# Deferring the expert-weight list and reworking the final-gain broadcast around the routing tail

A Trainium2 kernel in Tile, reviewed for correctness before it was run.

## The reference

~~~python
import math
import jax, jax.numpy as jnp
from jax import lax
import numpy as np
D_MODEL = 1024
BATCH = 1
SEQ = 1024
DEPTH = 1
MIX_WIDTH = D_MODEL
ATTN_WIDTH = MIX_WIDTH // 2
POOL_WIDTH = MIX_WIDTH - ATTN_WIDTH
N_DIFF_HEADS = 4
DIFF_HEAD_DIM = ATTN_WIDTH // (2 * N_DIFF_HEADS)
DIFF_VALUE_DIM = 2 * DIFF_HEAD_DIM
ROT_DIM = DIFF_HEAD_DIM // 4
ROPE_THETA = 500000.0
Q_BLOCK = 128
POOL_WINDOWS = (2, 4, 8, 16)
N_POOL_GROUPS = len(POOL_WINDOWS)
POOL_GROUP_DIM = POOL_WIDTH // N_POOL_GROUPS
IN_COLS = 3 * ATTN_WIDTH + POOL_WIDTH
N_EXPERT_GROUPS = 4
EXPERTS_PER_GROUP = 8
N_EXPERTS = N_EXPERT_GROUPS * EXPERTS_PER_GROUP
TOP_K_IN_GROUP = 2
D_EXPERT = D_MODEL // 2
MOE_BLOCK = 128
RMS_EPS = 1e-6
N_MOD = 6
kernel_name = "hybrid_diffattn_pool_hmoe_encoder"
def rms_norm(x, g):
    xf = x.astype(jnp.float32)
    y = xf * lax.rsqrt(jnp.mean(xf * xf, axis=-1, keepdims=True) + RMS_EPS)
    return (y * g.astype(jnp.float32)).astype(x.dtype)
def lambda_init_for(layer_idx):
    return 0.8 - 0.6 * math.exp(-0.3 * layer_idx)
def rope_tables(seq_len):
    pos = jnp.arange(seq_len, dtype=jnp.float32)
    inv_freq = ROPE_THETA ** (-jnp.arange(0, ROT_DIM, 2, dtype=jnp.float32) / ROT_DIM)
    ang = pos[:, None] * inv_freq[None, :]
    return jnp.cos(ang), jnp.sin(ang)
def apply_partial_rope(t, cos, sin):
    half = ROT_DIM // 2
    cs = cos[None, :, None, None, :].astype(t.dtype)
    sn = sin[None, :, None, None, :].astype(t.dtype)
    t1 = t[..., :half]
    t2 = t[..., half:ROT_DIM]
    return jnp.concatenate([t1 * cs - t2 * sn, t2 * cs + t1 * sn, t[..., ROT_DIM:]], axis=-1)
def diff_attention(q, k, v, lam, subln_g, lambda_init):
    B, S = q.shape[0], q.shape[1]
    cos, sin = rope_tables(S)
    q = apply_partial_rope(q, cos, sin) * (DIFF_HEAD_DIM ** -0.5)
    k = apply_partial_rope(k, cos, sin)
    nqb = S // Q_BLOCK
    qb = q.reshape(B, nqb, Q_BLOCK, N_DIFF_HEADS, 2, DIFF_HEAD_DIM).transpose(1, 0, 3, 4, 2, 5)
    kt = k.transpose(0, 2, 3, 1, 4)
    vt = v.transpose(0, 2, 1, 3)
    def block(qblk):
        s = jnp.einsum('bhcqd,bhckd->bhcqk', qblk, kt).astype(jnp.float32)
        a = jax.nn.softmax(s, axis=-1)
        w = a[:, :, 0] - lam * a[:, :, 1]
        return jnp.einsum('bhqk,bhkv->bhqv', w.astype(vt.dtype), vt)
    o = lax.map(block, qb)
    o = o.transpose(1, 0, 3, 2, 4).reshape(B, S, N_DIFF_HEADS, DIFF_VALUE_DIM)
    o = rms_norm(o, subln_g) * (1.0 - lambda_init)
    return o.reshape(B, S, N_DIFF_HEADS * DIFF_VALUE_DIM)
def multiscale_pool(u, w_pool, pool_scale):
    B, S = u.shape[0], u.shape[1]
    uf = u.astype(jnp.float32)
    cs = jnp.concatenate([jnp.zeros_like(uf[:, :1]), jnp.cumsum(uf, axis=1)], axis=1)
    pos = jnp.arange(S)
    outs = []
    for g, w in enumerate(POOL_WINDOWS):
        left = w // 2
        right = w - 1 - left
        lo = jnp.clip(pos - left, 0, S)
        hi = jnp.clip(pos + right + 1, 0, S)
        cnt = (hi - lo).astype(jnp.float32)
        mean = (cs[:, hi, g] - cs[:, lo, g]) / cnt[None, :, None]
        outs.append(mean - uf[:, :, g])
    d = jnp.stack(outs, axis=2).astype(u.dtype)
    y = jnp.einsum('bsgc,gcd->bsgd', d, w_pool) * pool_scale
    return y.reshape(B, S, N_POOL_GROUPS * POOL_GROUP_DIM)
def grouped_expert_ffn(xt, flat_e, flat_tok, flat_w, w_gate, w_up, w_down):
    N, D = xt.shape
    NK = flat_e.shape[0]
    order = jnp.argsort(flat_e)
    sorted_e = flat_e[order]
    counts = jax.ops.segment_sum(jnp.ones((NK,), jnp.int32), flat_e, num_segments=N_EXPERTS)
    starts = jnp.cumsum(counts) - counts
    padded = ((counts + MOE_BLOCK - 1) // MOE_BLOCK) * MOE_BLOCK
    pad_ends = jnp.cumsum(padded)
    pad_starts = pad_ends - padded
    rank = jnp.arange(NK, dtype=jnp.int32) - starts[sorted_e]
    dest = pad_starts[sorted_e] + rank
    n_blocks = -(-NK // MOE_BLOCK) + N_EXPERTS
    P = n_blocks * MOE_BLOCK
    row_tok = jnp.full((P,), N, jnp.int32).at[dest].set(flat_tok[order])
    row_w = jnp.zeros((P,), jnp.float32).at[dest].set(flat_w[order])
    block_e = jnp.minimum(
        jnp.searchsorted(pad_ends, jnp.arange(n_blocks, dtype=jnp.int32) * MOE_BLOCK, side='right'),
        N_EXPERTS - 1).astype(jnp.int32)
    x_pad = jnp.concatenate([xt, jnp.zeros((1, D), xt.dtype)], axis=0)
    xb = x_pad[row_tok].reshape(n_blocks, MOE_BLOCK, D)
    def expert_block(args):
        xblk, e = args
        hid = jax.nn.silu(xblk @ w_gate[e]) * (xblk @ w_up[e])
        return hid @ w_down[e]
    yb = lax.map(expert_block, (xb, block_e)).reshape(P, D)
    y = jnp.zeros((N + 1, D), jnp.float32).at[row_tok].add(yb.astype(jnp.float32) * row_w[:, None])
    return y[:N].astype(xt.dtype)
def hierarchical_moe(h, w_rg, b_rg, w_re, b_re, w_gate, w_up, w_down):
    B, S, D = h.shape
    N = B * S
    xt = h.reshape(N, D)
    g_logits = (xt @ w_rg).astype(jnp.float32) + b_rg.astype(jnp.float32)
    g_prob = jax.nn.softmax(g_logits, axis=-1)
    _, g_idx = lax.top_k(g_logits, 1)
    g_sel = g_idx[:, 0]
    tok = jnp.arange(N)
    g_p = g_prob[tok, g_sel]
    e_logits = ((xt @ w_re).astype(jnp.float32) + b_re.astype(jnp.float32)).reshape(N, N_EXPERT_GROUPS, EXPERTS_PER_GROUP)
    e_in = e_logits[tok, g_sel]
    e_prob = jax.nn.softmax(e_in, axis=-1)
    top_p, top_i = lax.top_k(e_prob, TOP_K_IN_GROUP)
    top_p = top_p / jnp.sum(top_p, axis=-1, keepdims=True)
    weights = g_p[:, None] * top_p
    expert_id = (g_sel[:, None] * EXPERTS_PER_GROUP + top_i).astype(jnp.int32)
    flat_tok = jnp.repeat(jnp.arange(N, dtype=jnp.int32), TOP_K_IN_GROUP)
    y = grouped_expert_ffn(xt, expert_id.reshape(-1), flat_tok, weights.reshape(-1), w_gate, w_up, w_down)
    return y.reshape(B, S, D)
def setup_inputs(seed: int = 0) -> dict:
    key = jax.random.key(seed)
    ks = jax.random.split(key, 24)
    f32 = jnp.float32
    D = D_MODEL
    nrm = lambda k, shape, s: jax.random.normal(k, shape, f32) * s
    return {
        "x": nrm(ks[0], (BATCH, SEQ, D), 1.0),
        "c": nrm(ks[1], (BATCH, D), 1.0),
        "w_ada": nrm(ks[2], (DEPTH, D, N_MOD * D), 0.3 * D ** -0.5),
        "b_ada": nrm(ks[3], (DEPTH, N_MOD * D), 0.02),
        "norm1_g": 1.0 + nrm(ks[4], (DEPTH, D), 0.02),
        "w_in": nrm(ks[5], (DEPTH, D, IN_COLS), D ** -0.5),
        "lambda_q1": nrm(ks[6], (DEPTH, DIFF_HEAD_DIM), 0.1),
        "lambda_k1": nrm(ks[7], (DEPTH, DIFF_HEAD_DIM), 0.1),
        "lambda_q2": nrm(ks[8], (DEPTH, DIFF_HEAD_DIM), 0.1),
        "lambda_k2": nrm(ks[9], (DEPTH, DIFF_HEAD_DIM), 0.1),
        "subln_g": 1.0 + nrm(ks[10], (DEPTH, DIFF_VALUE_DIM), 0.02),
        "w_pool": nrm(ks[11], (DEPTH, N_POOL_GROUPS, POOL_GROUP_DIM, POOL_GROUP_DIM), POOL_GROUP_DIM ** -0.5),
        "pool_scale": 1.0 + nrm(ks[12], (DEPTH, N_POOL_GROUPS, POOL_GROUP_DIM), 0.1),
        "w_out": nrm(ks[13], (DEPTH, MIX_WIDTH, D), MIX_WIDTH ** -0.5),
        "norm2_g": 1.0 + nrm(ks[14], (DEPTH, D), 0.02),
        "w_router_group": nrm(ks[15], (DEPTH, D, N_EXPERT_GROUPS), D ** -0.5),
        "b_router_group": nrm(ks[16], (DEPTH, N_EXPERT_GROUPS), 0.01),
        "w_router_expert": nrm(ks[17], (DEPTH, D, N_EXPERTS), D ** -0.5),
        "b_router_expert": nrm(ks[18], (DEPTH, N_EXPERTS), 0.01),
        "w_gate": nrm(ks[19], (DEPTH, N_EXPERTS, D, D_EXPERT), D ** -0.5),
        "w_up": nrm(ks[20], (DEPTH, N_EXPERTS, D, D_EXPERT), D ** -0.5),
        "w_down": nrm(ks[21], (DEPTH, N_EXPERTS, D_EXPERT, D), D_EXPERT ** -0.5),
        "final_g": 1.0 + nrm(ks[22], (D,), 0.02),
    }
def reference(x, c, w_ada, b_ada, norm1_g, w_in, lambda_q1, lambda_k1, lambda_q2, lambda_k2,
              subln_g, w_pool, pool_scale, w_out, norm2_g, w_router_group, b_router_group,
              w_router_expert, b_router_expert, w_gate, w_up, w_down, final_g):
    B, S, D = x.shape
    A = ATTN_WIDTH
    for l in range(DEPTH):
        lambda_init = lambda_init_for(l)
        mod = jax.nn.silu(c) @ w_ada[l] + b_ada[l]
        sh1, sc1, g1, sh2, sc2, g2 = jnp.split(mod, N_MOD, axis=-1)
        h = rms_norm(x, norm1_g[l]) * (1.0 + sc1[:, None]) + sh1[:, None]
        z = h @ w_in[l]
        q = z[..., :A].reshape(B, S, N_DIFF_HEADS, 2, DIFF_HEAD_DIM)
        k = z[..., A:2 * A].reshape(B, S, N_DIFF_HEADS, 2, DIFF_HEAD_DIM)
        v = z[..., 2 * A:3 * A].reshape(B, S, N_DIFF_HEADS, DIFF_VALUE_DIM)
        u = z[..., 3 * A:].reshape(B, S, N_POOL_GROUPS, POOL_GROUP_DIM)
        lam = (jnp.exp(jnp.sum(lambda_q1[l].astype(jnp.float32) * lambda_k1[l].astype(jnp.float32)))
               - jnp.exp(jnp.sum(lambda_q2[l].astype(jnp.float32) * lambda_k2[l].astype(jnp.float32)))
               + lambda_init)
        a_out = diff_attention(q, k, v, lam, subln_g[l], lambda_init)
        p_out = multiscale_pool(u, w_pool[l], pool_scale[l])
        mix = jnp.concatenate([a_out, p_out], axis=-1) @ w_out[l]
        x = x + g1[:, None] * mix
        h = rms_norm(x, norm2_g[l]) * (1.0 + sc2[:, None]) + sh2[:, None]
        y = hierarchical_moe(h, w_router_group[l], b_router_group[l], w_router_expert[l],
                             b_router_expert[l], w_gate[l], w_up[l], w_down[l])
        x = x + g2[:, None] * y
    return rms_norm(x, final_g)
_drawn_inputs = setup_inputs
def setup_inputs(seed=0):
    import zlib
    import numpy as np
    out = dict(_drawn_inputs(seed))
    spreads = {}
    factors = {'norm1_g': 8.0,
     'lambda_q1': 64.0,
     'lambda_k1': 64.0,
     'lambda_q2': 8.0,
     'lambda_k2': 64.0,
     'subln_g': 8.0,
     'pool_scale': 4.745,
     'norm2_g': 8.0,
     'b_router_group': 8.0,
     'b_router_expert': 8.0,
     'final_g': 8.075}
    for name, (base, spread) in spreads.items():
        noise = np.random.default_rng([zlib.crc32(name.encode()), seed]).standard_normal(out[name].shape)
        drawn = base * np.exp(spread * noise) if base else spread * noise
        out[name] = __import__('jax').numpy.asarray(drawn.astype(out[name].dtype))
    for name, factor in factors.items():
        out[name] = (out[name] * factor).astype(out[name].dtype)
    return out
~~~

## The kernel before

This version passed the check below.

Parts that the change does not touch are left out, as marked.

~~~python
from contextlib import ExitStack
import numpy as np
import concourse.bass as bass
import concourse.tile as tile
from concourse import mybir
from concourse._compat import with_exitstack
F32 = mybir.dt.float32
F32R = mybir.dt.float32r
BF16 = mybir.dt.bfloat16
I32 = mybir.dt.int32
AF = mybir.ActivationFunctionType
OP = mybir.AluOpType
AX = mybir.AxisListType
PSUM = bass.MemoryType.PSUM
P = 128
D = 1024
S = 1024
T = S // P
KD = D // P
NH = 4
NE = 32
DE = 512
KF = DE // P
EPS = 1e-6
WINDOWS = (2, 4, 8, 16)
PAD = 8
NSLAB = 50
LAM0 = 0.8 - 0.6
FAR = 4096.0
LAM_MAX = 1e30
TINY = 2.0 ** -45
SQ_MAX = float(np.finfo(np.float32).max) * TINY ** 2
LOAD = 28
AHEAD = 4
ORDER = ["qr", "kr", "v0", "q0", "k0", "u3", "v1", "u2", "q1", "k1", "u1", "q2", "k2", "u0", "v2", "v3"]
ROT = 16
START = 12
STEP = "S0 T0 P0 d1 x1 H0 M0 O L C D0 X0 S1 T1 P1 H1 M1 o Q"
LOADS = {n: 1 for n in range(20, 30)}
FILL = range(33, 41)
LOAD_RATE = 2
BATCH = [0, 0, 0, 1, 1, 2, 2, 2]
PLAN = {3: "r0 r0", 4: "r0 v0", 5: "k0 r1", 6: "p0 r1 r1", 7: "v1 k1"}
LAST = "p1 w10 r2 n7 r2 r2 k2 w4 c0 p2"
EARLY = {4: 6, 5: 2, 6: 4, 7: 6}
ROWS = [5, 8, 11, 13]
MODS = {0: 1, 1: 2, 2: 2, **{m: 3 for m in range(3, 12)}}
WO = 7
STACK = (9, 10, 14)
FIRST = (16 - START) // 2
ML = 6
WARM = {3: 4, 4: 4, 5: 4, 6: 4}
WARM1 = 8
DOWN = 4
WQ = 5
YN = 2
PIN = True
HTJ = 2
X_AT = {5: 0, 6: 1, 9: 2, 10: 3}
X_AT0 = {8: 0, 9: 1, 10: 2, 11: 3}
@with_exitstack
def block_kernel(ctx: ExitStack, tc: tile.TileContext, A):
    nc = tc.nc
    cst = ctx.enter_context(tc.tile_pool(name="cst", bufs=1))
    small = ctx.enter_context(tc.tile_pool(name="small", bufs=3))
    big = ctx.enter_context(tc.tile_pool(name="big", bufs=NSLAB))
    dram = ctx.enter_context(tc.tile_pool(name="dram", bufs=1, space=bass.MemoryType.DRAM))
    class Pinned:
        def __init__(self, eng):
            self.eng = eng
        def __getattr__(self, op):
            def run(*args, **kw):
                ins = getattr(self.eng, op)(*args, **kw)
                return tc.keep_in_program_order(ins) if self.eng.engine in pins else ins
            return run
    pins = set()
    EN = [e.engine for e in (nc.tensor, nc.vector, nc.scalar, nc.gpsimd)]
    pe, dve, act, pool = (Pinned(e) for e in (nc.tensor, nc.vector, nc.scalar, nc.gpsimd))
    def slab(name, shape=(1024,), dt=F32):
        n = int(np.prod(shape))
        t = big.tile([P, 1024], dt, name=name, tag="s")[:, :n]
        if len(shape) == 2:
            t = t.rearrange("p (a b) -> p a b", a=shape[0])
        elif len(shape) == 3:
            t = t.rearrange("p (a b c) -> p a b c", a=shape[0], b=shape[1])
        return t
    def sm(name, shape, dt=F32, bufs=None):
        return small.tile([P, *shape], dt, name=name, tag=name, bufs=bufs)
    def dma(dst, src):
        tc.keep_in_program_order(nc.sync.dma_start(dst, src))
    def act_dma(dst, src):
        tc.keep_in_program_order(nc.scalar.dma_start(dst, src))
    def pool_dma(dst, src):
        tc.keep_in_program_order(nc.gpsimd.dma_start(dst, src))
    def f(ap):
        return ap.bitcast(F32)
    def split(src, hi, lo, eng=None):
        act.activation(hi, src, AF.Copy)
        if eng is pool:
            pool_tt(lo, src, f(hi), OP.subtract)
# ... lines 101 to 108 left out
    mhalf = cst.tile([P, 8], F32, name="mhalf")
# ... lines 110 to 114 left out
    def bcast_row(dst, src, n):
        dma(dst, bass.AP(tensor=src.tensor, offset=src.offset, ap=[[0, P], [1, n]]))
    cols = cst.tile([P, 88], F32, name="cols")
    dma(cols, A["cols"])
    bsc, bsh, n1g = (cols[:, 8 * i:8 * i + 8] for i in range(1, 4))
    b4 = cols[:, 48:80].rearrange("p (c k) -> p c k", c=4)
    n2g = cols[:, 40:48]
    subg = cols[:, 32:33]
    fg = cols[:, 0:8]
    pscale = cols[:, 33:37]
    br = cst.tile([1, 36], F32, name="br")
    dma(br, A["b_r"])
    xt = []
    for k in range(KD):
        t = slab(f"xt{k}")
        dma(t, A["xT"][k])
        xt.append(t)
    ident = cst.tile([P, P], F32, name="ident")
    jp = slab("jp", (P,))
    pool.iota(jp, pattern=[[1, P]], base=0, channel_multiplier=-1, allow_small_or_imprecise_dtypes=True)
    dve.tensor_scalar(ident, jp, 0.0, None, op0=OP.is_equal)
    tri = cst.tile([P, P], BF16, name="tri")
    dve.tensor_scalar(tri, jp, 0.0, None, op0=OP.is_gt)
    one = cst.tile([P, 1], F32, name="one")
    dve.memset(one, 1.0)
    ones = one.to_broadcast([P, P])
    one_b = cst.tile([P, 1], BF16, name="one_b")
    dve.memset(one_b, 1.0)
    ones_b = one_b.to_broadcast([P, P])
    slots = cst.tile([P, P], F32, name="slots")
    pool.iota(slots, pattern=[[1, P]], base=0, channel_multiplier=0, allow_small_or_imprecise_dtypes=True)
    desc = cst.tile([P, 8], F32, name="desc")
    pool.iota(desc, pattern=[[-1, 8]], base=8, channel_multiplier=0, allow_small_or_imprecise_dtypes=True)
    bounds = cst.tile([P, 7], F32, name="bounds")
    pool.iota(bounds, pattern=[[P, 7]], base=P, channel_multiplier=0, allow_small_or_imprecise_dtypes=True)
    tok1 = cst.tile([P, T, 2, 2], F32, name="tok1")
    for k in range(2):
        pool.iota(tok1[:, :, k, 0], pattern=[[P, T]], base=-int(FAR), channel_multiplier=1,
                       allow_small_or_imprecise_dtypes=True)
        pool.iota(tok1[:, :, k, 1], pattern=[[2 * P, T]], base=k - int(FAR), channel_multiplier=2,
                       allow_small_or_imprecise_dtypes=True)
    wr = cst.tile([P, KD, 36], F32, name="wr")
    qd = dram.tile([2, 4, P, S], F32, name="qd")
    kd = dram.tile([2, 4, P, S], F32, name="kd")
    vd = dram.tile([NH, 2, P, S], F32, name="vd")
    mxd = dram.tile([2, 2, 2, P, 2, 512], F32, name="mxd")
    wod = dram.tile([KD, 2, P, D], F32, name="wod")
    rowd = dram.tile([4, D], F32, name="rowd")
    x2d = dram.tile([S, D], F32, name="x2d")
    yd = dram.tile([2 * S, D], F32, name="yd")
    xnd = dram.tile([S, D], F32, name="xnd")
    mvd = dram.tile([T, P, 2, 3, NE], F32, name="mvd")
    ix2 = cst.tile([P, 2, NE], I32, name="ix2")
    tlast = cst.tile([P, 1], F32, name="tlast")
    LV = cst.tile([P, NE], F32, name="LV")
    ix = cst.tile([P, 2, NE], I32, name="ix")
# ... lines 171 to 175 left out
    RW = {}
    def w_next():
        g = len(RW)
        if g < len(seq):
            e, i = seq[g]
            RW[e, i] = slab(f"we{e}_{i}")
            dma(RW[e, i], A["w_exp"][e, i])
    def gather(dst, col):
        pool.indirect_dma_start(
            out=dst, out_offset=None, in_=xnd,
            in_offset=bass.IndirectOffsetOnAxis(ap=col, axis=0), bounds_check=S - 1, oob_is_err=False)
    SC = []
    def scatter(src, col):
        s = pool.indirect_dma_start(
            out=yd, out_offset=bass.IndirectOffsetOnAxis(ap=col, axis=0), in_=src, in_offset=None,
            bounds_check=2 * S - 1, oob_is_err=False)
        for o in SC:
            tc.declare_no_dep(s.ins, o.ins, reason="each row is written once")
        SC.append(s)
    RINGS = {}
    def ring(name, n, shape=(1024,), dt=F32):
        r = RINGS.setdefault(name, [[], 0])
        if len(r[0]) < n:
            r[0].append(slab(f"{name}{len(r[0])}", shape, dt))
        r[1] += 1
        return r[0][(r[1] - 1) % n]
    def we_split(e, i):
        if i < 8 + DOWN:
            w = RW[e, i]
            hi, lo = ring("wh", WQ, dt=F32R), ring("wl", WQ, dt=F32R)
            split(w, hi, lo)
            RW[e, i] = hi, lo
    with tc.tile_pool(name="ps0", bufs=2, space=PSUM) as psum, tc.tile_pool(name="ps1", bufs=2, space=PSUM) as psum1, \
            tc.tile_pool(name="ps2", bufs=2, space=PSUM) as psum2:
        def shaped(t, shape):
            t = t[:, :int(np.prod(shape))]
            return t.rearrange("p (a b) -> p a b", a=shape[0]) if len(shape) == 2 else t
        def pt(name, shape=(1024,)):
            return shaped(psum.tile([P, 1024], F32, name=name, tag="p"), shape)
        def pw(name, shape):
            return shaped(psum1.tile([P, 512], F32, name=name, tag="w"), shape)
        def po(name, shape):
            return shaped(psum2.tile([P, 512], F32, name=name, tag="o"), shape)
        pins.update(EN)
        def rows(p, c):
            for k in range(8):
                pe.matmul(p[:, k * P:(k + 1) * P], c[:, k:k + 1].to_broadcast([P, P]), ident, start=True, stop=True)
            return p
        wsp = {}
        def w_load(m):
            w = slab(f"win{m}", (KD, P))
            dma(w, A["w_in"][m])
            wsp[m] = w
        def w_split(m, eng=None):
            w = wsp[m]
            hi, lo = slab(f"wih{m}", (KD, P), F32R), slab(f"wil{m}", (KD, P), F32R)
            split(w, hi, lo, eng)
            wsp[m] = hi, lo
        gs, sh = (cst.tile([P, 8], F32, name=n) for n in ("gs", "sh"))
        cB = slab("cB")
        pcB = rows(pt("pcB"), cols[:, 80:88])
        WA = {}
        def wa_load(k):
            for i in range(2):
                WA[k, i] = slab(f"wt{i}_{k}")
                dma(WA[k, i], A["w_ada"][i, k])
        def wa_sum(k, i):
            w = WA.pop((k, i))
            dve.scalar_tensor_tensor(w, w, 1.0, cB, op0=OP.mult, op1=OP.mult, accum_out=(gs, sh)[i][:, k:k + 1])
        def wa_add(k):
            for c, b, g in ((gs, bsc, n1g[:, k:k + 1]), (sh, bsh, 1.0)):
                c = c[:, k:k + 1]
                act.activation(c, c, AF.Identity, bias=b[:, k:k + 1], scale=g)
        dve.scalar_tensor_tensor(bsc, bsc, 1.0, n1g, op0=OP.add, op1=OP.mult)
        wa_load(0)
# ... lines 251 to 256 left out
        for k in range(KD):
            sq = slab(f"sq{k}") if k else ssq
            act.activation(sq, xt[k], AF.Square)
            if k:
                dve.tensor_tensor(ssq, ssq, sq, op=OP.add)
        act.activation(cB, pcB, AF.Silu)
        pwarm = po("pwarm", (512,))
        def warm(x, n):
            for _ in range(n):
                pe.matmul(pwarm[:, 0:P], ident, x[:, 0:P], start=True, stop=True)
        for k, n in WARM.items():
            warm(xt[k], n)
        pss = pw("pss", (T,))
        for t in range(T):
            pe.matmul(pss[:, t:t + 1], ssq[:, t * P:(t + 1) * P], one, start=True, stop=True)
        wa_sum(0, 0)
        r8 = sm("xr8", (T,))
        rsqrt(r8, pss, T, 1.0 / D, "xr")
        wa_sum(0, 1)
        warm(xt[0], WARM1)
        prs = rows(pt("prs"), r8)
        rstd = slab("rstd")
        wa_sum(1, 0)
        w_split(0)
        wa_add(0)
        wa_sum(1, 1)
        act.activation(rstd, prs, AF.Copy)
        wa_add(1)
        hh, hl = [], []
        def norm1(k):
            dve.tensor_tensor(xt[k], xt[k], rstd, op=OP.mult)
        def norm1_high(k):
            hh.append(slab(f"hh{k}", dt=F32R))
            act.activation(hh[k], xt[k], AF.Identity, bias=sh[:, k:k + 1], scale=gs[:, k:k + 1])
        def norm1_rest(k):
            act.activation(xt[k], xt[k], AF.Identity, bias=sh[:, k:k + 1], scale=gs[:, k:k + 1])
        def norm1_low(k):
            hl.append(slab(f"hl{k}", dt=F32R))
            dve.tensor_tensor(hl[k], xt[k], f(hh[k]), op=OP.subtract)
        rope_c, rope_s = slab("rope_c"), slab("rope_s")
# ... lines 297 to 299 left out
        PZ, PF = {}, {}
        def project(m, h, ks, parts=(0, 1)):
            hi, lo = wsp[m]
            if m not in PZ:
                p = pt("pz_" + ORDER[m]) if m != 2 else None
                PZ[m] = [pw(f"pz_{ORDER[m]}_{i}", (512,)) if p is None else p[:, i * 512:(i + 1) * 512] for i in range(2)]
                PF[m] = p
            cs = slice(h * 512, (h + 1) * 512)
# ... lines 308 to 314 left out
        def pool_mix(g, pz):
            w = WINDOWS[g]
            cur = u = slab(f"ub{g}")
            act.activation(u, pz, AF.Copy)
            ends = sm("ends", (2, 16 + PAD))
            pool.memset(ends, 0.0)
# ... lines 321 to 392 left out
        mcol = cst.tile([P, 4, 8], F32, name="mcol")
# ... lines 394 to 430 left out
        RC = {}
        def router_weights():
            ws = slab("ws", (KD + 1, 36))
            wsum, ws = ws[:, KD], ws[:, 0:KD]
            RC["bias"] = cst.tile([P, 36], F32, name="rbias")
# ... lines 436 to 445 left out
        ST = {}
# ... lines 447 to 463 left out
        Y8 = cst.tile([P, NH, T], F32, name="Y8")
        PS, PO = {}, {}
        its = [(h, i) for h in range(NH) for i in range(T)]
        N = len(its)
# ... lines 468 to 547 left out
        def roots(h):
# ... lines 549 to 554 left out
            later.append(roots_out(h, r0, ss, y8))
        def roots_out(h, r0, ss, y8):
            yield
            dve.tensor_tensor(y8, y8, r0, op=OP.mult)
# ... lines 559 to 638 left out
        for m, nm in enumerate(ORDER):
# ... lines 640 to 667 left out
            if m == 3:
# ... lines 669 to 671 left out
                lams = cst.tile([P, 4], F32, name="lams")
                nlam = lams[:, 3:4]
                subg8 = cst.tile([P, 1], F32, name="subg8")
# ... lines 675 to 697 left out
        PARTS = [[4, 5, 6, 7], [0], [1], [2], [3]]
# ... lines 699 to 716 left out
        OP_ = {}
# ... lines 718 to 757 left out
        RK = cst.tile([P, T, 2], F32, name="RK")
        cums = cst.tile([P, T + 1, NE], BF16, name="cums")
# ... lines 760 to 763 left out
        RS = cst.tile([P, T], F32, name="RS")
        def flip(t, h):
# ... lines 766 to 768 left out
            for b in range(4):
                k = 4 * h + b
                pe.transpose(p[:, b], X2[t][:, k * P:(k + 1) * P], ident)
            act.activation(HT2[t][:, 4 * h:4 * h + 4], p, AF.Copy)
        def norm2(t):
            sq = XN[t] = slab(f"xn{t}")
            ss = sm("ss", (1,))
            pool_dma(x2d[t * P:(t + 1) * P], X2[t])
            if t == T - 1:
                dve.scalar_tensor_tensor(sq, X2[t], 1.0, X2[t], op0=OP.mult, op1=OP.mult, accum_out=ss)
            else:
                act.activation(sq, X2[t], AF.Square, accum_out=ss)
            rsqrt(RS[:, t:t + 1], ss, 1, 1.0 / D, "n2r", eng=dve if t == T - 1 else pool)
        def norm2_out(t):
            xn = XN.pop(t)
            dve.scalar_tensor_tensor(xn, X2[t], RS[:, t:t + 1], MB[0], op0=OP.mult, op1=OP.mult)
            if t == T - 1:
                XN[t] = xn
                return
            norm2_shift(t, xn)
        def norm2_shift(t, xn):
            dve.tensor_tensor(xn, xn, MB[1], op=OP.add)
            (act_dma if t == T - 1 else pool_dma)(xnd[t * P:(t + 1) * P], xn)
        RT, LG = {}, {}
        def part(c, *shape):
            s, used, _, n = RT[c]
            m = n * int(np.prod(shape))
            x = s[:, used[0]:used[0] + m]
            used[0] += m
            if len(shape) == 2:
                return x.rearrange("p (t a b) -> p t a b", t=n, a=shape[0])
            return x.rearrange("p (t a) -> p t a", t=n)
        def router(t):
            hT = HT2.pop(t)
            for k in range(KD):
                pe.matmul(plg[:, t % 2], hT[:, k], wr[:, k], start=(k == 0), stop=(k == KD - 1))
            c = BATCH[t]
            if c not in RT:
                RT[c] = slab(f"rt{c}"), [0], BATCH.index(c), BATCH.count(c)
                LG[c] = part(c, 36)
            dve.scalar_tensor_tensor(LG[c][:, t - RT[c][2]], plg[:, t % 2], RS[:, t:t + 1], RC["bias"], op0=OP.mult, op1=OP.add)
        def over(x, *shape):
            for _ in shape:
                x = x[..., None]
            return x.to_broadcast([*x.shape[:len(x.shape) - len(shape)], *shape])
        def first_hot(c, dst, x, top, n):
            j = part(c, 1)[:, :, 0]
            d = desc[:, None, 8 - n:8].to_broadcast([P, RT[c][3], n])
            if isinstance(top, float):
                dve.scalar_tensor_tensor(dst, x, top, d, op0=OP.is_equal, op1=OP.mult)
# ... lines 819 to 823 left out
        def route(c):
            L, t0, nt = LG.pop(c), *RT[c][2:]
            lg, le = L[:, :, 0:4], L[:, :, 4:36].rearrange("p t (g e) -> p t g e", g=4)
            top, se, mx, m2, den = (part(c, 1)[:, :, 0] for _ in range(5))
# ... lines 828 to 831 left out
            dve.tensor_tensor(g4, lg, over(top, 4), op=OP.subtract)
            act.activation(eg, g4, AF.Exp)
            first_hot(c, og, g4, 0.0, 4)
            dve.tensor_tensor(t32, le, over(og, 8), op=OP.mult)
            dve.tensor_reduce(es, t32.rearrange("p t g e -> p t e g"), axis=AX.X, op=OP.add)
            dve.tensor_reduce(top, es, axis=AX.X, op=OP.max)
            dve.tensor_tensor(es, es, over(top, 8), op=OP.subtract)
            act.activation(ee, es, AF.Exp)
            yield
            first_hot(c, oe[0], es, 0.0, 8)
# ... lines 842 to 844 left out
            yield
            ob = sm("ob", (4, NE), BF16, bufs=2)[:, 0:nt]
            for k in range(2):
                dve.tensor_tensor(oh[:, :, k].rearrange("p t (g e) -> p t g e", g=4), over(og, 8),
                                  oe[k][:, :, None, :].to_broadcast([P, nt, 4, 8]), op=OP.mult)
            dve.tensor_tensor(ob, oh[:, :, 0], oh[:, :, 1], op=OP.add)
            for t in range(nt):
                dve.tensor_tensor(cums[:, t0 + t + 1], cums[:, t0 + t], ob[:, t], op=OP.add)
            MV = slab("mv", (nt, 2, 3 * NE)).rearrange("p t k (a e) -> p t k a e", a=3)
            flat = lambda x: x.rearrange("p t k a -> p (t k) a")
            def values(v, a, b):
                dve.tensor_tensor(MV.rearrange("p t k a e -> p (t k) a e")[:, :, a:b],
                                  flat(oh)[:, :, None, :].to_broadcast([P, 2 * nt, b - a, NE]), over(flat(v), NE),
                                  op=OP.mult)
            values(tok1[:, t0:t0 + nt], 0, 2)
            MVS[c] = oh, ob, MV
            yield
            dve.tensor_reduce(se, eg, axis=AX.X, op=OP.add)
# ... lines 863 to 869 left out
        def rank(c):
            oh, ob, MV = MVS[c]
            t0, nt = RT[c][2:]
            PK, pR = slab(f"pk{c}", (nt, 2, P)), pw(f"pR{c}", (nt, NE))
            for t in range(nt):
                pe.matmul(pR[:, t], tri, ob[:, t], start=True, stop=False)
                pe.matmul(pR[:, t], ones_b, cums[:, t0 + t], start=False, stop=True)
            own, r = PK[:, :, :, 0:NE], RK[:, t0:t0 + nt]
            dve.tensor_tensor(own, pR[:, :, None, :].to_broadcast([P, nt, 2, NE]), oh, op=OP.mult)
            dve.tensor_reduce(r, own, axis=AX.X, op=OP.add)
            for t in range(nt):
                dve.tensor_tensor(PK[:, t], slots[:, None, :].to_broadcast([P, 2, P]), over(r[:, t], P), op=OP.is_equal)
            MVS[c] = PK, MV
        def place(c):
            PK, MV = MVS[c]
            t0, nt = RT[c][2:]
            for t in range(nt):
                for k in range(2):
                    pe.matmul(lists, PK[:, t, k], MV[:, t, k, 0:2].rearrange("p a b -> p (a b)"),
                              start=(t0 + t + k == 0), stop=(t0 + t + k == T))
        def place_weights(p):
            for c in MVS:
                PK, MV = MVS[c]
                t0, nt = RT[c][2:]
                for t in range(nt):
                    for k in range(2):
                        pe.matmul(p, PK[:, t, k], MV[:, t, k, 2], start=(t0 + t + k == 0), stop=(t0 + t + k == T))
                args = mvd[t0:t0 + nt].rearrange("t p k a e -> p t k a e"), MV
                if t0 + nt < T:
                    dma(*args)
                else:
                    stores.append(args)
        pwarm2, CP = [], []
        def warm2(n):
            if not pwarm2:
                pwarm2.append(pt("pwarm2"))
            for _ in range(n):
                pe.matmul(pwarm2[0][:, 0:P], ident, ident, start=True, stop=True)
        MB = [slab("gB"), slab("shB")]
        for i in (1, 2):
            bcast_row(MB[i - 1], rowd[i:i + 1], D)
        steps = {}
        def plan(what):
            for x in what.split():
                c = int(x[1:])
                if x[0] == "r":
                    if c not in steps:
                        steps[c] = route(c)
                    next(steps[c], 1)
                elif x[0] == "v":
                    for _ in steps[c]:
                        pass
                elif x[0] == "c":
                    CP.append(pw("pn", (NE,)))
                    pe.matmul(CP[0], ones_b, cums[:, T], start=True, stop=True)
                elif x[0] == "n":
                    norm2_shift(c, XN.pop(c))
                elif x[0] == "k":
                    rank(c)
# ... lines 929 to 932 left out
        for t in range(T + 1):
            if t < T:
                out_products(t, 0, (0,))
            if t >= 1:
                flip(t - 1, 0)
                flip(t - 1, 1)
                norm2_out(t - 1)
            if t < T:
                out_products(t, 0, (1,))
                out_add(t, 0)
            if t >= 1:
                router(t - 1)
            if t < T - 1:
                out_part(t, 4)
                norm2(t)
            elif t == T - 1:
                plan(PLAN[t])
                out_part(t, 4, (0,))
                out_part(t, 4, (1,))
                norm2(t)
            for _ in range(EARLY.get(t, 0)):
                w_next()
            if t < T - 1:
                plan(PLAN.get(t, ""))
            if t in (5, 6):
                we_split(*seq[t - 5])
        plan(LAST)
        dve.tensor_scalar(ix, lists.rearrange("p (a b) -> p a b", a=2), FAR, None, op0=OP.add)
        XG = [X2[t] for t in (T - 2, T - 1)]
        gather(XG[0], ix[:, 0, 0:1])
        gather(XG[1], ix[:, 0, 1:2])
        most = cst.tile([P, 2], F32, name="most")
        nri = cst.tile([P, 1], I32, name="nri")
        dve.tensor_reduce(most[:, 0:1], CP[0], axis=AX.X, op=OP.max)
        mj = cst.tile([P, 7], F32, name="mj")
        dve.tensor_scalar(mj, bounds, most[:, 0:1], None, op0=OP.is_lt, op1=OP.add, accum_out=most[:, 1:2])
        dve.tensor_copy(nri, most[:, 1:2])
        plan("v2")
        warm2(9)
        wl = pw("wlist", (NE,))
        place_weights(wl)
        dve.tensor_copy(LV, wl)
        pool_dma(*stores.pop())
        pins.clear()
    nr = nc.values_load(nri[0:1, 0:1], min_val=0, max_val=7)
    with tc.tile_pool(name="ps7", bufs=1, space=PSUM) as psum:
        with tc.If(nr > 0):
            with tc.For_i(0, nr):
                nc.vector.tensor_scalar(RK, RK, -float(P), None, op0=OP.add)
                LV2 = slab("rlv", (NE,))
                pl = psum.tile([P, 3 * NE], F32, name="rl")
                for a in range(2):
                    MV, PK = slab(f"rmv{a}", (4, 2, 3 * NE)), slab(f"rpk{a}", (4, 2, P))
                    nc.sync.dma_start(MV.rearrange("p t k e -> p t (k e)"),
                                      mvd[4 * a:4 * a + 4].rearrange("t p k a e -> p t (k a e)"))
                    for b in range(4):
                        for k in range(2):
                            t = 4 * a + b
                            nc.vector.tensor_scalar(PK[:, b, k], slots, RK[:, t, k:k + 1], None, op0=OP.is_equal)
                            nc.tensor.matmul(pl, PK[:, b, k], MV[:, b, k],
                                             start=(t == 0 and k == 0), stop=(t == T - 1 and k == 1))
                nc.vector.tensor_copy(LV2, pl[:, 64:96])
                nc.vector.tensor_scalar(ix2, pl[:, 0:64].rearrange("p (a b) -> p a b", a=2), FAR, None, op0=OP.add)
                with tc.For_i(0, NE) as e:
# ... lines 997 to 1002 left out
                    for i in range(12):
                        w.append(slab(f"rw{i}"))
                        nc.sync.dma_start(w[i], A["w_exp"][bass.ds(e, 1), i].rearrange("a p f -> p (a f)"))
                    y, hs = slab("ry"), slab("rhs")
                    xg = slab("rxg")
                    gather(xg, col[:, 0])
                    px = psum.tile([P, KD, P], F32, name="rpx")
                    for k in range(KD):
                        nc.tensor.transpose(px[:, k], xg[:, k * P:(k + 1) * P], ident)
                    xT = slab("rxT", (KD, P))
                    nc.scalar.activation(xT, px, AF.Copy)
                    pg = psum.tile([P, 2, 512], F32, name="rpg")
                    for n in range(2):
# ... lines 1016 to 1020 left out
                    ph = psum.tile([P, KF, P], F32, name="rph")
                    for k in range(KF):
                        nc.tensor.transpose(ph[:, k], hs[:, 512 + k * P:512 + (k + 1) * P], ident)
                    hT = slab("rhT", (KF, P))
                    nc.vector.tensor_copy(hT, ph)
                    py = psum.tile([P, 2, 512], F32, name="rpy")
                    for h in range(2):
                        for k in range(KF):
                            nc.tensor.matmul(py[:, h], hT[:, k], w[8 + k][:, h * 512:(h + 1) * 512],
                                             start=(k == 0), stop=(k == KF - 1))
                    nc.scalar.activation(y, py.rearrange("p a b -> p (a b)"), AF.Copy, scale=wc)
                    scatter(y, col[:, 1])
    pins.update(EN)
    out = A["out"]
    with tc.tile_pool(name="ps5", bufs=2, space=PSUM) as psum, tc.tile_pool(name="ps6", bufs=4, space=PSUM) as psum1:
        def pt(name):
            return psum.tile([P, 1024], F32, name=name, tag="p")
        def pq(name, shape=(512,)):
            t = psum1.tile([P, 512], F32, name=name, tag="q")[:, :int(np.prod(shape))]
            if len(shape) == 2:
                t = t.rearrange("p (a b) -> p a b", a=shape[0])
            return t
        XF, Y, OH, G2 = [], [], [], []
        XT, PG, PU, HS, HT, PY = {}, {}, {}, {}, {}, {}
        PX = {}
        def make_x(e, step):
            a, second = divmod(step, 2)
            if not second:
                p = PX[a] = pq(f"px{e}_{a}", (4, P))
                for b in range(4):
                    k = 4 * a + b
                    pe.transpose(p[:, b], XG[e % 2][:, k * P:(k + 1) * P], ident)
            else:
                x = XT[e, a] = ring("xs", 3, (2, 4, P), F32R)
                split(PX.pop(a), x[:, 0], x[:, 1])
        def products(e, i):
            w, RW[e, i] = RW[e, i], None
            if i < 8:
                hi, lo = w
                if i % 4 == 0:
                    (PG, PU)[i // 4][e] = pq(f"pg{e}_{i}")
                p = (PG, PU)[i // 4][e]
                for j in range(2):
# ... lines 1064 to 1066 left out
            else:
                k = i - 8
                if k == 0:
                    PY[e] = pt(f"py{e}")
                for h in range(2):
                    cs = slice(h * 512, (h + 1) * 512)
# ... lines 1073 to 1076 left out
        def hidden(e):
            dve.tensor_tensor(HS[e], HS[e], PU.pop(e), op=OP.mult)
        def hidden_t(e):
            hs = HS.pop(e)
            p = pq(f"pht{e}", (KF, P))
            for k in range(KF):
                pe.transpose(p[:, k], hs[:, k * P:(k + 1) * P], ident)
            HT[e] = ring("hth", 1, (2, DOWN, P), F32R), DOWN < KF and ring("ht", 1, (KF, P))
            split(p[:, :DOWN], HT[e][0][:, 0], HT[e][0][:, 1])
            if DOWN < KF:
                act.activation(HT[e][1][:, DOWN:], p[:, DOWN:], AF.Copy)
        def first_sum(t, eng):
            eng.tensor_tensor(Y[2 * t], Y[2 * t], Y[2 * t + 1], op=OP.add)
        act.activation(tlast, one, AF.Silu)
        for g in range(2, AHEAD):
            we_split(*seq[g])
        for step in (0, 2, 1, 3):
            make_x(0, step)
        for g, (e, i) in enumerate(seq):
            while len(RW) < min(g + 1 + LOAD, len(seq)):
                w_next()
            if len(RW) == len(seq) and not XF:
                for t in range(T):
                    XF.append(slab(f"xf{t}"))
                    dma(XF[t], x2d[t * P:(t + 1) * P])
                G2.append(slab("g2B"))
                bcast_row(G2[0], rowd[3:4], D)
            if g + AHEAD < len(seq):
                we_split(*seq[g + AHEAD])
            products(e, i)
            if i >= 8:
                e += 1
            j = i + 4 * (4 <= i < 8) - 4 * (i >= 8)
            if j == 0:
                if e > 0:
                    hidden(e - 1)
                if e + 2 < NE:
# ... lines 1114 to 1116 left out
            if j == 4 - (e == 0) and e < NE:
                HS[e] = ring("hx", 1, (512,))
                act.activation(HS[e], PG.pop(e), AF.Silu)
            if j == 8 and e > 0 or j == 7 and e == NE:
                y = ring("y", YN)
                act.activation(y, PY.pop(e - 1), AF.Copy, scale=LV[:, e - 1:e])
                if e < NE:
                    scatter(y, ix[:, 1, e - 1:e])
# ... lines 1125 to 1128 left out
                pool.memset(zero, 0.0)
                scatter(zero, ix[:, 1, NE - 1:NE])
            if (i, e) == (0, 3):
                OH.append(slab("onehot"))
                dve.tensor_copy(tlast, ix[:, 0, NE - 1:NE])
                pool.iota(OH[0], pattern=[[1, S]], base=0, channel_multiplier=0, allow_small_or_imprecise_dtypes=True)
                pool.tensor_scalar(OH[0], OH[0], tlast, None, op0=OP.is_equal)
            if i == 4 and e == NE - 1:
                for t in range(T):
                    for k in range(2):
                        Y.append(slab(f"fy{t}_{k}"))
                        dma(Y[-1], yd.rearrange("(t k) d -> k t d", k=2)[k, t * P:(t + 1) * P])
            if i == 8 and e == NE:
                for t in range(3):
                    first_sum(t, dve)
                for t in range(4, 6):
                    first_sum(t, pool)
            if j == 11 and e == NE - 1:
                hidden(e)
                hidden_t(e)
            if e + 1 < NE and j in (X_AT if e else X_AT0):
                make_x(e + 1, (X_AT if e else X_AT0)[j])
    g2B = G2[0]
    psum = ctx.enter_context(tc.tile_pool(name="ps8", bufs=3, space=PSUM))
    SS, RF, YP = {}, {}, {}
    for t in range(-1, T + 2):
        if t == -1:
            first_sum(3, dve)
        if 6 <= t + 5 < T:
            first_sum(t + 5, pool)
        if t + 1 < T:
            p = YP[t + 1] = psum.tile([P, 2, 512], F32, name=f"yp{t + 1}", tag="yp")
            for h in range(2):
                cs = slice(h * 512, (h + 1) * 512)
                pe.matmul(p[:, h], ident, Y[2 * t + 2][:, cs], start=True, stop=False)
                pe.matmul(p[:, h], OH[0][:, (t + 1) * P:(t + 2) * P], ylast[:, cs], start=False, stop=True)
            if t == 0:
                fgB = rows(psum.tile([P, D], F32, name="fgB", bufs=1), fg)
        if 0 <= t < T:
            y0, y1 = Y[2 * t:2 * t + 2]
            dve.tensor_tensor(y0, YP.pop(t).rearrange("p a b -> p (a b)"), g2B, op=OP.mult)
            dve.tensor_tensor(y0, y0, XF[t], op=OP.add)
            SS[t] = sm("fss", (1,))
            act.activation(y1, y0, AF.Square, accum_out=SS[t])
        if 0 <= t - 1 < T:
            RF[t - 1] = sm("frs", (1,))
            rsqrt(RF[t - 1], SS[t - 1], 1, 1.0 / D, "fr")
        if 0 <= t - 2 < T:
            y0, y1 = Y[2 * t - 4:2 * t - 2]
            for h in range(2 if t - 2 == T - 1 else 1):
                cs = slice(h * 512, (h + 1) * 512) if t - 2 == T - 1 else slice(0, D)
                dve.scalar_tensor_tensor(y1[:, cs], y0[:, cs], RF[t - 2], fgB[:, cs], op0=OP.mult, op1=OP.mult)
                (act_dma if h else dma)(out[(t - 2) * P:(t - 1) * P, cs], y1[:, cs])
def _layouts(inp):
    g = {k: np.asarray(v) for k, v in inp.items()}
    a = {}
    x = g["x"][0]
# ... lines 1186 to 1244 left out
    a["w_exp"] = we
    return a
def kernel(**inputs):
    import concourse.bacc as bacc
# ... lines 1249 to 1251 left out
    A = {n: nc.dram_tensor(f"in_{n}", a.shape, mybir.dt.from_np(a.dtype), kind="ExternalInput").ap()
         for n, a in arrays.items()}
    A["out"] = nc.dram_tensor("out", (S, D), F32, kind="ExternalOutput").ap()
    with tile.TileContext(nc) as tc:
        block_kernel(tc, A)
    r = run_bass_kernel_spmd(nc, [{f"in_{n}": a for n, a in arrays.items()}], core_ids=[0])
    return r.results[0]["out"].reshape(1, S, D)
~~~

## The change

The change shortens the critical tail between routing and the first expert. The matmuls that place the routing weights into `LV` move past the overflow block into the expert phase, where `LV` is first needed, and only the `mvd` stores stay ahead of it. The ranking of batch 1 moves behind the last output projection and its norm. The broadcast of the final gain is built during the last expert and kept in SBUF, so the closing loop can use four PSUM buffers in place of three.

~~~diff
--- before.py
+++ after.py
@@ -39,9 +39,9 @@
 LOADS = {n: 1 for n in range(20, 30)}
 FILL = range(33, 41)
 LOAD_RATE = 2
 BATCH = [0, 0, 0, 1, 1, 2, 2, 2]
-PLAN = {3: "r0 r0", 4: "r0 v0", 5: "k0 r1", 6: "p0 r1 r1", 7: "v1 k1"}
+PLAN = {3: "r0 r0", 4: "r0 v0", 5: "k0 r1", 6: "p0 r1 r1", 7: "v1"}
 LAST = "p1 w10 r2 n7 r2 r2 k2 w4 c0 p2"
 EARLY = {4: 6, 5: 2, 6: 4, 7: 6}
 ROWS = [5, 8, 11, 13]
 MODS = {0: 1, 1: 2, 2: 2, **{m: 3 for m in range(3, 12)}}
@@ -191,8 +191,12 @@
             bounds_check=2 * S - 1, oob_is_err=False)
         for o in SC:
             tc.declare_no_dep(s.ins, o.ins, reason="each row is written once")
         SC.append(s)
+    def rows(p, c):
+        for k in range(8):
+            pe.matmul(p[:, k * P:(k + 1) * P], c[:, k:k + 1].to_broadcast([P, P]), ident, start=True, stop=True)
+        return p
     RINGS = {}
     def ring(name, n, shape=(1024,), dt=F32):
         r = RINGS.setdefault(name, [[], 0])
         if len(r[0]) < n:
@@ -216,12 +220,8 @@
             return shaped(psum1.tile([P, 512], F32, name=name, tag="w"), shape)
         def po(name, shape):
             return shaped(psum2.tile([P, 512], F32, name=name, tag="o"), shape)
         pins.update(EN)
-        def rows(p, c):
-            for k in range(8):
-                pe.matmul(p[:, k * P:(k + 1) * P], c[:, k:k + 1].to_broadcast([P, P]), ident, start=True, stop=True)
-            return p
         wsp = {}
         def w_load(m):
             w = slab(f"win{m}", (KD, P))
             dma(w, A["w_in"][m])
@@ -886,20 +886,8 @@
             for t in range(nt):
                 for k in range(2):
                     pe.matmul(lists, PK[:, t, k], MV[:, t, k, 0:2].rearrange("p a b -> p (a b)"),
                               start=(t0 + t + k == 0), stop=(t0 + t + k == T))
-        def place_weights(p):
-            for c in MVS:
-                PK, MV = MVS[c]
-                t0, nt = RT[c][2:]
-                for t in range(nt):
-                    for k in range(2):
-                        pe.matmul(p, PK[:, t, k], MV[:, t, k, 2], start=(t0 + t + k == 0), stop=(t0 + t + k == T))
-                args = mvd[t0:t0 + nt].rearrange("t p k a e -> p t k a e"), MV
-                if t0 + nt < T:
-                    dma(*args)
-                else:
-                    stores.append(args)
         pwarm2, CP = [], []
         def warm2(n):
             if not pwarm2:
                 pwarm2.append(pt("pwarm2"))
@@ -949,8 +937,9 @@
                 plan(PLAN[t])
                 out_part(t, 4, (0,))
                 out_part(t, 4, (1,))
                 norm2(t)
+                plan("k1")
             for _ in range(EARLY.get(t, 0)):
                 w_next()
             if t < T - 1:
                 plan(PLAN.get(t, ""))
@@ -968,12 +957,11 @@
         dve.tensor_scalar(mj, bounds, most[:, 0:1], None, op0=OP.is_lt, op1=OP.add, accum_out=most[:, 1:2])
         dve.tensor_copy(nri, most[:, 1:2])
         plan("v2")
         warm2(9)
-        wl = pw("wlist", (NE,))
-        place_weights(wl)
-        dve.tensor_copy(LV, wl)
-        pool_dma(*stores.pop())
+        for c in MVS:
+            t0, nt = RT[c][2:]
+            (pool_dma if t0 + nt == T else dma)(mvd[t0:t0 + nt].rearrange("t p k a e -> p t k a e"), MVS[c][1])
         pins.clear()
     nr = nc.values_load(nri[0:1, 0:1], min_val=0, max_val=7)
     with tc.tile_pool(name="ps7", bufs=1, space=PSUM) as psum:
         with tc.If(nr > 0):
@@ -1091,8 +1079,15 @@
         for g in range(2, AHEAD):
             we_split(*seq[g])
         for step in (0, 2, 1, 3):
             make_x(0, step)
+        wl = pq("wlist", (NE,))
+        for c, (PK, MV) in MVS.items():
+            t0, nt = RT[c][2:]
+            for t in range(nt):
+                for k in range(2):
+                    pe.matmul(wl, PK[:, t, k], MV[:, t, k, 2], start=(t0 + t + k == 0), stop=(t0 + t + k == T))
+        dve.tensor_copy(LV, wl)
         for g, (e, i) in enumerate(seq):
             while len(RW) < min(g + 1 + LOAD, len(seq)):
                 w_next()
             if len(RW) == len(seq) and not XF:
@@ -1143,14 +1138,17 @@
                     first_sum(t, dve)
                 for t in range(4, 6):
                     first_sum(t, pool)
             if j == 11 and e == NE - 1:
+                pf = rows(pt("pfg"), fg)
                 hidden(e)
                 hidden_t(e)
+                fgB = slab("fgB")
+                act.activation(fgB, pf, AF.Copy)
             if e + 1 < NE and j in (X_AT if e else X_AT0):
                 make_x(e + 1, (X_AT if e else X_AT0)[j])
     g2B = G2[0]
-    psum = ctx.enter_context(tc.tile_pool(name="ps8", bufs=3, space=PSUM))
+    psum = ctx.enter_context(tc.tile_pool(name="ps8", bufs=4, space=PSUM))
     SS, RF, YP = {}, {}, {}
     for t in range(-1, T + 2):
         if t == -1:
             first_sum(3, dve)
@@ -1161,10 +1159,8 @@
             for h in range(2):
                 cs = slice(h * 512, (h + 1) * 512)
                 pe.matmul(p[:, h], ident, Y[2 * t + 2][:, cs], start=True, stop=False)
                 pe.matmul(p[:, h], OH[0][:, (t + 1) * P:(t + 2) * P], ylast[:, cs], start=False, stop=True)
-            if t == 0:
-                fgB = rows(psum.tile([P, D], F32, name="fgB", bufs=1), fg)
         if 0 <= t < T:
             y0, y1 = Y[2 * t:2 * t + 2]
             dve.tensor_tensor(y0, YP.pop(t).rearrange("p a b -> p (a b)"), g2B, op=OP.mult)
             dve.tensor_tensor(y0, y0, XF[t], op=OP.add)
~~~

## The check

The check is the build for the chip, then a run in the instruction-level simulator with its race detector on. The run must end, and the outputs must be finite and agree with the reference within bounds. The ways it can end:

A. it passes
B. a data race: two accesses to the same memory (SBUF, PSUM or DRAM) that nothing orders, a PSUM bank conflict among them
C. a semaphore race: a wait that different increments can meet, or an increment or clear that is not ordered with a wait and can change what the wait sees
D. deadlock or hang: instructions wait on each other for ever, whether the build finds the cycle, the simulator stops, or the run times out
E. NaN or inf turns up in an output or on the way
F. wrong values: finite, but they differ from the reference by more than the check allows
G. a read of memory that was never written or still holds another tile's data, or an access out of bounds
H. the build refuses the kernel: no space, an operand or instruction that the hardware rules do not allow, or a check of the builder such as low-precision accumulation
I. the chip stops the program with an error

## The review, before the run

**Slab slots across the overflow block (least trusted).** `PK` and `MV` of the three batches used to die at `place_weights`. They now stay live over `tc.If(nr > 0)`, because `pe.matmul(wl, PK[:, t, k], MV[:, t, k, 2], ...)` comes after it. That adds six slabs of tag "s".
- Live at the `If`: `EARLY` loads 6+2+4+6 = 18 weight slabs. Two are split, leaving 16 raw and 4 in the `wh`/`wl` rings. With `XG` 2 and `PK`/`MV` 6 the total is 28.
- Inside: `rlv` 1, `rmv`/`rpk` 4, `rw` 12, and `ry`, `rhs`, `rxg`, `rxT`, `rhT` 5, which makes 22.
- The sum is 50, and `NSLAB = 50`. It fits even if nothing inside were released early. `rmv`/`rpk` end before the inner loop, so the real peak is about 46.

**Start of the expert phase.** Before the `seq` loop there are 14 raw, 8 ring, 2 `XG`, 2 `xs` and 6 `PK`/`MV` slabs, or 32. The eleven further loads at g=0 reach 43. `PK`/`MV` are freed by PE work that waits on none of those loads.

**`wl` in PSUM.** `pq("wlist", (NE,))` is the third tile of tag "q" with four buffers, after the two `px0` tiles; `pg0` takes the fourth. `pu0` reuses a `px0` slot freed by its split. `wl` is freed by `dve.tensor_copy(LV, wl)`, which waits on no later PE work. The group starts only at t=0, k=0 and stops only at t=7, k=1. `MVS` keeps insertion order 0, 1, 2, and no other group shares that bank.

**`LV`.** Its visible reader is `scale=LV[:, e - 1:e]`, first reached with e=1 and j=8, well after the copy. The overflow path builds its own `LV2`.

**`mvd`.** The stores follow `plan("v2")`, so all three planes of every `MV` are written. All batches have been ranked, so `MVS[c][1]` is `MV` and not `ob`. Queues and layouts match the old code. Tile tracks the DRAM tile, so the loop's loads wait for the stores.

**Moving `k1`.** `rank(1)` now follows `norm2(7)`, and `p1` still comes later in `LAST`. `norm2(7)` needs a finished `X2[7]`, and `pR1` asks for a "w" slot, not one of the projection's "p" slots. `ob1` is read before `ob2` is written. `pk1` takes its slab after `xn7` instead of before, which adds no demand.

**`rows` at outer scope.** It uses only `pe` and `ident`, both defined earlier, and its first caller comes later.

**`pfg` and `fgB`.**
- The condition `j == 11 and e == NE - 1` holds once, at i=7 of expert 31.
- `pt` has two buffers. `py30` is evacuated at j=8, so `pfg` and `py31` both get slots.
- ACT copies `pfg` to an SBUF slab, an exact fp32 copy of the same broadcast.
- Visible slabs then: rings 10, `XF` 8, `g2B` 1, `fy` 16, `onehot` 1, `xs` 3, `hx` 1, `hth` 1, `y` 2, `fgB` 1, so 44 plus at most a few transients.

**`ps8`.** Four tiles of [128, 2, 512] fp32 take two banks each, eight in all. `ps5` and `ps6` are closed, and the old `fgB` PSUM tile is gone. The PSUM page of the Trainium skill gives eight 2 KiB banks per partition, so the pool fits exactly. Each half of `yp` is one bank with its own start and stop.

**Names and numerics.** `stores` simply goes unused. `PK`, `MV`, `c` and `t0` at function level do not leak into closures, which have their own locals. Operands and summation order are unchanged, and the last multiply now reads SBUF in place of PSUM.

Chances: A 88, B 1, C 1, D 5, E 1, F 1, G 1, H 2, I 0.

Forecast: A

## The result

The version passed the check. It also gave the right result on a Trainium2 chip.

## Which parts matter

Each of these was run through the same check:

- the change without its part at lines 195 to 223 (from `RINGS = {}`) of the kernel before: passed the check
- the change without its part at lines 890 to 953 (from `def place_weights(p):`) of the kernel before: was refused by the build ("ValueError: too many values to unpack (expected 2) /   line 1263, in kernel: block_kernel(tc, A) /   line 959, in block_kernel: plan(LAST)")
- the change without its part at lines 1152 to 1166 (from `psum = ctx.enter_context(tc.tile_pool(name="ps8", bufs=3, space=PSUM))`) of the kernel before: passed the check

## Why

The riskiest places are the ranking order, the longer life of `PK` and `MV`, the two new PSUM tiles, and the closing pool. The version passed, and three runs with a part left out narrow what mattered.

**Ranking order.** `route` leaves `MVS[c] = oh, ob, MV`, and `rank` replaces it by `MVS[c] = PK, MV`. `PLAN[7]` no longer holds "k1", so the new `plan("k1")` after `norm2(t)` is the only call that ranks batch 1. `LAST` opens with "p1", whose `place` runs `PK, MV = MVS[c]`. The run without this call, which also kept the now unused `place_weights`, was refused: "ValueError: too many values to unpack (expected 2)" at `plan(LAST)`. This is the one dependency inside the change that the runs prove. The new store loop takes `MVS[c][1]`, which would be `ob` for an unranked batch without any unpacking error, but `place` comes first and stops such a build.

**Slabs across the overflow block.** Three `PK` and three `MV` slabs now live until the matmuls into `wl`. Before the `If` the printed code shows 16 raw weights, 4 ring slabs, 2 of `XG` and these 6, which makes 28. Inside the block the visible slabs are 1 + 4 + 12 + 5 = 22. The sum is 50, the value of `NSLAB`, with every inner slab counted as live at once. Slots are assigned when the kernel is built, and the build ended, so they sufficed. By this count a smaller `NSLAB`, or more `EARLY` loads, would leave too few slots; neither was run.

**Values across the overflow block.** The loop rewrites `RK`, but `PK` was already built from the unshifted ranks and the loop fills its own `rpk` slabs. The late `wl` therefore still places the first 128 rows of each expert. Rebuilding `PK` from `RK` after the loop would give wrong weights whenever the loop had run (not run).

**`wl` and `LV`.** `wl` is the third "q" tile of four, after the two `px0` tiles. Its group starts only at `t0 + t + k == 0` and stops only at `t0 + t + k == T`, that is t = 7, k = 1. The copy into `LV` precedes the `seq` loop in code order, and the visible reader `scale=LV[:, e - 1:e]` comes inside it, so the dependency is tracked.

**`mvd`.** The stores stand after `plan("v2")`, when every plane of `MV` has been written, and before the loop that loads them back. They are tracked through the DRAM tile.

**`pfg` and `fgB`.** The condition `j == 11 and e == NE - 1` holds only for i = 7 of the last expert, so the tile is made once. The "p" tag has two buffers and `py30` is evacuated at j = 8, so `pfg` and `py31` both find room.

**Closing pool.** Four tiles of 1024 fp32 take two banks each, all eight banks. The old `fgB` took two more, so four `yp` buffers with that tile kept would need ten (not run). The run without this part kept three buffers and the PSUM `fgB`, six banks plus two, and passed. The part is therefore optional for correctness.

**`rows`.** The run without its move passed. A `with` block opens no Python scope, so the old definition was reachable by the later call as well.

The evidence does not settle whether the overflow loop ran a trip on the checked inputs, since `nr` may be zero. Nor does it show how many slabs were free at the tightest point.

## On a chip

This version also gave the right result on a Trainium2 chip, so the simulator pass does not stand alone here. Nothing shown says whether that run entered the overflow loop, or how many runs and inputs were tried. By the PSUM page of the Trainium skill a bank collision can return wrong data, so other inputs or timings rest on the dependencies in the code and not on one clean run.

## The review in hindsight

The forecast was right. The deciding step was to count the longer-lived slabs, "The sum is 50, and `NSLAB = 50`". The bank count of the closing pool, eight of eight, also held.

The sentence "All batches have been ranked, so `MVS[c][1]` is `MV` and not `ob`" named the dependency that the build error later showed: without `plan("k1")`, batch 1 still holds three values. The review noted that `p1` still comes later in `LAST`, but it did not say that the `PLAN` edit and the new `plan("k1")` stand or fall together.

One real weakness is that the review did not ask what the overflow loop does to values the late matmuls use. It rewrites `RK`, and the move is safe because `PK` was built beforehand; the review argued there about slots and noted only that the overflow path has its own `LV2`. Another small one is "an exact fp32 copy" for the ScalarE copy, which was stated without a source.

## What to carry to other kernels

When work moves past a loop, count the buffers it now keeps alive through that loop, and check that the loop changes nothing the late work reads. When a step leaves one schedule table and is called by hand elsewhere, find the first consumer and confirm that the new call still precedes it; here the build refused the version without the call. When a PSUM pool gains a buffer, recount the banks in full; here four two-bank buffers fill all eight banks per partition and leave no room for a tile left behind.
